# Hybrid stick-breaking attention, gated linear attention and convolutional feed-forward block

A Trainium2 kernel in Tile, and a series of changes to it. Each change is traced through the code, then its result is given.

The first phase normalises and transposes `x`, splits activations and weights into high and low F32R parts, and runs the input projections on TensorE; the gated linear recurrence, a generator, is interleaved with the q, k and v projections. The second phase computes stick-breaking attention per block and head with sigmoids on ScalarE and a reversed product scan on VectorE, while `ffn` runs the output projection, the causal convolution and the gated feed-forward. Intermediate results pass through DRAM tiles such as `qs`, `kvs`, `gvo` and `osc`. A loop over blocks advances the attention generator `later` between the yields of `ffn`, paced by `clock` and bounded below by `need`. Semaphores and slot waits come from the tracked reads and writes of each tile, so the order in which the code emits a write and a read decides what the read waits for.

## The reference

~~~python
import jax, jax.numpy as jnp
from jax import lax
import numpy as np
D_MODEL = 1024
BATCH = 1
SEQ = 2048
DEPTH = 1
SB_HEAD_DIM = 64
SB_WIDTH = D_MODEL // 2
SB_HEADS = SB_WIDTH // SB_HEAD_DIM
GLA_HEADS = 4
GLA_WIDTH = D_MODEL - SB_WIDTH
GLA_DV = GLA_WIDTH // GLA_HEADS
GLA_DK = GLA_DV // 2
GLA_KEY_WIDTH = GLA_HEADS * GLA_DK
GLA_GATE_RANK = 16
GLA_GATE_NORMALIZER = 16.0
GLA_CHUNK = 64
Q_BLOCK = 128
D_FF = 2816
CONV_WIDTH = 3
EPS = 1e-6
IN_SPLITS = (SB_WIDTH, SB_WIDTH, SB_WIDTH,
             GLA_KEY_WIDTH, GLA_KEY_WIDTH, GLA_WIDTH,
             GLA_GATE_RANK, GLA_WIDTH)
IN_COLS = sum(IN_SPLITS)
kernel_name = "hybrid_stickbreak_gla_convffn"
def rms_norm(x, g):
    xf = x.astype(jnp.float32)
    y = xf * lax.rsqrt(jnp.mean(xf * xf, axis=-1, keepdims=True) + EPS)
    return (y * g.astype(jnp.float32)).astype(x.dtype)
def head_rms_norm(o, g):
    B, H, S, d = o.shape
    of = o.astype(jnp.float32)
    of = of * lax.rsqrt(jnp.mean(of * of, axis=-1, keepdims=True) + EPS)
    of = jnp.transpose(of, (0, 2, 1, 3)).reshape(B, S, H * d)
    return (of * g.astype(jnp.float32)).astype(o.dtype)
def to_heads(t, n_heads):
    B, S, W = t.shape
    return jnp.transpose(t.reshape(B, S, n_heads, W // n_heads), (0, 2, 1, 3))
def stick_breaking_attention(q, k, v):
    B, H, S, d = q.shape
    scale = d ** -0.5
    outs = []
    for i in range(S // Q_BLOCK):
        q0 = i * Q_BLOCK
        kn = q0 + Q_BLOCK
        z = jnp.einsum('bhqd,bhkd->bhqk', q[:, :, q0:kn], k[:, :, :kn]).astype(jnp.float32) * scale
        t_idx = q0 + jnp.arange(Q_BLOCK)[:, None]
        s_idx = jnp.arange(kn)[None, :]
        strict = s_idx < t_idx
        log1m = jnp.where(strict, -jax.nn.softplus(z), 0.0)
        after = lax.cumsum(log1m, axis=3, reverse=True) - log1m
        w = jnp.where(strict, jnp.exp(jax.nn.log_sigmoid(z) + after), 0.0)
        outs.append(jnp.einsum('bhqk,bhkd->bhqd', w.astype(v.dtype), v[:, :, :kn]))
    return jnp.concatenate(outs, axis=2)
def gla_chunked(q, k, v, log_a):
    B, H, S, dk = q.shape
    dv = v.shape[-1]
    C = GLA_CHUNK
    N = S // C
    f32 = jnp.float32
    qf = q.astype(f32).reshape(B, H, N, C, dk) * (dk ** -0.5)
    kf = k.astype(f32).reshape(B, H, N, C, dk)
    vf = v.astype(f32).reshape(B, H, N, C, dv)
    b = jnp.cumsum(log_a.astype(f32).reshape(B, H, N, C, dk), axis=3)
    b_last = b[:, :, :, -1:, :]
    q_dec = qf * jnp.exp(b)
    k_inv = kf * jnp.exp(-b)
    k_end = kf * jnp.exp(b_last - b)
    causal = jnp.tril(jnp.ones((C, C), dtype=f32))
    attn = jnp.einsum('bhnik,bhnjk->bhnij', q_dec, k_inv) * causal
    o_intra = jnp.einsum('bhnij,bhnjv->bhniv', attn, vf)
    chunk_kv = jnp.einsum('bhnck,bhncv->bhnkv', k_end, vf)
    decay = jnp.exp(b_last[:, :, :, 0, :])
    def step(state, inp):
        kv_n, dec_n = inp
        return dec_n[..., None] * state + kv_n, state
    init = jnp.zeros((B, H, dk, dv), dtype=f32)
    _, prev = lax.scan(step, init, (jnp.moveaxis(chunk_kv, 2, 0), jnp.moveaxis(decay, 2, 0)))
    prev = jnp.moveaxis(prev, 0, 2)
    o_inter = jnp.einsum('bhnck,bhnkv->bhncv', q_dec, prev)
    return (o_intra + o_inter).reshape(B, H, S, dv).astype(v.dtype)
def causal_depthwise_conv(u, w, bias):
    S = u.shape[1]
    up = jnp.pad(u, ((0, 0), (CONV_WIDTH - 1, 0), (0, 0)))
    out = bias
    for tap in range(CONV_WIDTH):
        out = out + w[tap] * up[:, tap:tap + S]
    return out
def setup_inputs(seed: int = 0) -> dict:
    key = jax.random.key(seed)
    ks = jax.random.split(key, 16)
    nrm = lambda k, shape, s: jax.random.normal(k, shape, dtype=jnp.float32) * s
    gain = lambda k, shape: 1.0 + 0.02 * jax.random.normal(k, shape, dtype=jnp.float32)
    return {
        "x": nrm(ks[0], (BATCH, SEQ, D_MODEL), 1.0),
        "attn_norm_g": gain(ks[1], (DEPTH, D_MODEL)),
        "w_in": nrm(ks[2], (DEPTH, D_MODEL, IN_COLS), D_MODEL ** -0.5),
        "w_gate_up": nrm(ks[3], (DEPTH, GLA_GATE_RANK, GLA_KEY_WIDTH), GLA_GATE_RANK ** -0.5),
        "b_gate_up": nrm(ks[4], (DEPTH, GLA_KEY_WIDTH), 0.1),
        "sb_out_g": gain(ks[5], (DEPTH, SB_WIDTH)),
        "gla_out_g": gain(ks[6], (DEPTH, GLA_WIDTH)),
        "w_out": nrm(ks[7], (DEPTH, D_MODEL, D_MODEL), D_MODEL ** -0.5),
        "ffn_norm_g": gain(ks[8], (DEPTH, D_MODEL)),
        "w_ffn_up": nrm(ks[9], (DEPTH, D_MODEL, 2 * D_FF), D_MODEL ** -0.5),
        "conv_w": nrm(ks[10], (DEPTH, CONV_WIDTH, 2 * D_FF), CONV_WIDTH ** -0.5),
        "conv_b": nrm(ks[11], (DEPTH, 2 * D_FF), 0.01),
        "w_ffn_down": nrm(ks[12], (DEPTH, D_FF, D_MODEL), D_FF ** -0.5),
        "final_norm_g": gain(ks[13], (D_MODEL,)),
    }
def reference(x, attn_norm_g, w_in, w_gate_up, b_gate_up, sb_out_g, gla_out_g, w_out,
              ffn_norm_g, w_ffn_up, conv_w, conv_b, w_ffn_down, final_norm_g):
    offsets = list(np.cumsum(IN_SPLITS)[:-1])
    for l in range(DEPTH):
        h = rms_norm(x, attn_norm_g[l])
        proj = h @ w_in[l]
        sb_q, sb_k, sb_v, g_q, g_k, g_v, g_lr, g_og = jnp.split(proj, offsets, axis=-1)
        o_sb = stick_breaking_attention(to_heads(sb_q, SB_HEADS), to_heads(sb_k, SB_HEADS),
                                        to_heads(sb_v, SB_HEADS))
        o_sb = head_rms_norm(o_sb, sb_out_g[l])
        log_a = jax.nn.log_sigmoid((g_lr @ w_gate_up[l] + b_gate_up[l]).astype(jnp.float32)) / GLA_GATE_NORMALIZER
        o_gla = gla_chunked(to_heads(g_q, GLA_HEADS), to_heads(g_k, GLA_HEADS),
                            to_heads(g_v, GLA_HEADS), to_heads(log_a, GLA_HEADS))
        o_gla = head_rms_norm(o_gla, gla_out_g[l]) * jax.nn.silu(g_og)
        x = x + jnp.concatenate([o_sb, o_gla], axis=-1) @ w_out[l]
        h = rms_norm(x, ffn_norm_g[l])
        u = causal_depthwise_conv(h @ w_ffn_up[l], conv_w[l], conv_b[l])
        a, val = jnp.split(u, 2, axis=-1)
        x = x + (jax.nn.silu(a) * val) @ w_ffn_down[l]
    return rms_norm(x, final_norm_g)
_drawn_inputs = setup_inputs
def setup_inputs(seed=0):
    import zlib
    import numpy as np
    out = dict(_drawn_inputs(seed))
    spreads = {}
    factors = {'b_gate_up': 3.629,
     'sb_out_g': 4.625,
     'gla_out_g': 7.774,
     'ffn_norm_g': 4.874,
     'conv_b': 8.0,
     'final_norm_g': 2.743}
    for name, (base, spread) in spreads.items():
        noise = np.random.default_rng([zlib.crc32(name.encode()), seed]).standard_normal(out[name].shape)
        drawn = base * np.exp(spread * noise) if base else spread * noise
        out[name] = __import__('jax').numpy.asarray(drawn.astype(out[name].dtype))
    for name, factor in factors.items():
        out[name] = (out[name] * factor).astype(out[name].dtype)
    return out
~~~

## The kernel

This version passes the check below.

~~~python
from contextlib import ExitStack
import concourse.bass as bass
import concourse.tile as tile
from concourse import mybir
from concourse.masks import make_identity
from concourse._compat import with_exitstack
F32 = mybir.dt.float32
F32R = mybir.dt.float32r
AF = mybir.ActivationFunctionType
ALU = mybir.AluOpType
AX = mybir.AxisListType
PSUM = bass.MemoryType.PSUM
DRAM = bass.MemoryType.DRAM
P = 128
D = 1024
KT = D // P
S = 2048
NTOK = S // P
TB = 512
NB = S // TB
HD = 64
SBH = 8
SBW = 512
NPAIR = 2
C = 64
DFF = 2816
NCH = DFF // P
EPS = 1e-6
NEG = -1e30
OFF_Q, OFF_K, OFF_V, OFF_GQK, OFF_GV, OFF_LR, OFF_OG = 0, 512, 1024, 1536, 2048, 2560, 2576
GROUPS = (8, 7, 7)
@with_exitstack
def hybrid_block_kernel(ctx, tc, x, attn_norm_g, w_in, w_gate_up, b_gate_up, sb_out_g,
                        gla_out_g, w_out, ffn_norm_g, w_ffn_up, conv_w, conv_b,
                        w_ffn_down, final_norm_g, out):
    nc = tc.nc
    x = x[0]
    w_in, w_gate_up, w_out = w_in[0], w_gate_up[0], w_out[0]
    w_ffn_up, w_ffn_down = w_ffn_up[0], w_ffn_down[0]
    conv_w = conv_w[0]
    out = out[0]
    const = ctx.enter_context(tc.tile_pool(name="const", bufs=1))
    dram = ctx.enter_context(tc.tile_pool(name="dram", bufs=1, space=DRAM))
    ident = const.tile([P, P], F32, name="ident")
    make_identity(nc, ident)
    nhalf = const.tile([P, 4], F32, name="nhalf")
    nc.vector.memset(nhalf, -0.5)
    one = const.tile([P, 1], F32, name="one")
    nc.vector.memset(one, 1.0)
    bgate = const.tile([P, NPAIR], F32, name="bgate")
    nc.sync.dma_start(out=bgate, in_=b_gate_up.rearrange("o (j p) -> p (o j)", p=P))
    g_o = const.tile([P, KT], F32, name="g_o")
    nc.sync.dma_start(out=g_o[:, 0:4], in_=sb_out_g.rearrange("o (j p) -> p (o j)", p=P))
    nc.sync.dma_start(out=g_o[:, 4:8], in_=gla_out_g.rearrange("o (j p) -> p (o j)", p=P))
    dec = [const.tile([P, S // C], F32, name=f"dec{j}") for j in range(NPAIR)]
    qs = [[dram.tile([P, 2, TB], F32R, name=f"qs{h}_{b}") for b in range(NB)] for h in range(SBH)]
    kvs = [[dram.tile([P, 2, TB], F32R, name=f"kvs{h}_{b}") for b in range(NB)] for h in range(SBH)]
    gs = [[dram.tile([3, P, TB], F32, name=f"gs{j}_{b}") for b in range(NB)] for j in range(NPAIR)]
    gvo = [dram.tile([TB, 2, 512], F32, name=f"gvo{b}") for b in range(NB)]
    osc = [dram.tile([TB, D], F32, name=f"osc{b}") for b in range(NB)]
    def rstd_of(pool, ss, n, width, tag):
        ms = pool.tile([P, width], F32, tag=tag + "m", name=tag + "m")
        nc.gpsimd.tensor_scalar(out=ms, in0=ss, scalar1=1.0 / n, scalar2=EPS, op0=ALU.mult, op1=ALU.add)
        r = pool.tile([P, width], F32, tag=tag + "r", name=tag + "r")
        nc.gpsimd.tensor_tensor(out=r, in0=ms, in1=nhalf[:, :width], op=ALU.pow)
        return r
    def norm_rows(pool, src, gain, dst, tag):
        ss = pool.tile([P, 1], F32, tag=tag + "s", name=tag + "s")
        nc.scalar.activation(dst, src, AF.Square, accum_out=ss)
        r = rstd_of(pool, ss, D, 1, tag)
        nc.vector.scalar_tensor_tensor(out=dst, in0=src, scalar=r, in1=gain, op0=ALU.mult, op1=ALU.mult)
    def split_psum(hi, lo, ps, scale=None):
        if scale is None:
            nc.scalar.activation(hi, ps, AF.Copy)
            nc.vector.tensor_tensor(out=lo, in0=ps, in1=hi.bitcast(F32), op=ALU.subtract)
        else:
            nc.scalar.activation(hi, ps, AF.Identity, scale=scale)
            nc.vector.scalar_tensor_tensor(out=lo, in0=ps, scalar=scale, in1=hi.bitcast(F32),
                                           op0=ALU.mult, op1=ALU.subtract)
    def split_w(hi, lo, raw):
        nc.scalar.activation(hi, raw, AF.Copy)
        nc.gpsimd.tensor_tensor(out=lo, in0=raw, in1=hi.bitcast(F32), op=ALU.subtract)
    with ExitStack() as c1:
        hp = c1.enter_context(tc.tile_pool(name="hp", bufs=1))
        wp = c1.enter_context(tc.tile_pool(name="wp", bufs=8))
        wr = c1.enter_context(tc.tile_pool(name="wr", bufs=2))
        ev = c1.enter_context(tc.tile_pool(name="ev", bufs=2))
        pm = c1.enter_context(tc.tile_pool(name="pm", bufs=5, space=PSUM))
        pt = c1.enter_context(tc.tile_pool(name="pt", bufs=3, space=PSUM))
        hh = [hp.tile([P, KT, TB], F32R, name=f"hh{b}") for b in range(NB)]
        hl = [hp.tile([P, KT, TB], F32R, name=f"hl{b}") for b in range(NB)]
        wv = w_in.rearrange("(k p) c -> p k c", p=P)
        def load_chunk(off):
            his, los = [], []
            for k2 in range(KT // 2):
                raw = wr.tile([P, 2, 512], F32, tag="raw", name="raw")
                nc.sync.dma_start(out=raw, in_=wv[:, 2 * k2:2 * k2 + 2, off:off + 512])
                hi = wp.tile([P, 2, 512], F32R, tag="w", name="whi")
                lo = wp.tile([P, 2, 512], F32R, tag="w", name="wlo")
                split_w(hi, lo, raw)
                his += [hi[:, 0, :], hi[:, 1, :]]
                los += [lo[:, 0, :], lo[:, 1, :]]
            return his, los
        def mm_ps():
            return pm.tile([P, 512], F32, tag="mm", name="mm")
        def mm_feat(w, b, f):
            ps = mm_ps()
            whi, wlo = w
            fs = slice(f * P, (f + 1) * P)
            for k in range(KT):
                nc.tensor.matmul(ps, whi[k][:, fs], hh[b][:, k, :], start=(k == 0), stop=False)
                nc.tensor.matmul(ps, whi[k][:, fs], hl[b][:, k, :], start=False, stop=False)
                nc.tensor.matmul(ps, wlo[k][:, fs], hh[b][:, k, :], start=False, stop=(k == KT - 1))
            return ps
        def mm_tok(w, b, t):
            ps = mm_ps()
            whi, wlo = w
            ts = slice(t * P, (t + 1) * P)
            for k in range(KT):
                nc.tensor.matmul(ps, hh[b][:, k, ts], whi[k], start=(k == 0), stop=False)
                nc.tensor.matmul(ps, hh[b][:, k, ts], wlo[k], start=False, stop=False)
                nc.tensor.matmul(ps, hl[b][:, k, ts], whi[k], start=False, stop=(k == KT - 1))
            return ps
        def gv_block(w, b):
            for t in range(4):
                ps = mm_tok(w, b, t)
                gt = ev.tile([P, 512], F32, tag="gt", name="gt")
                nc.scalar.activation(gt, ps, AF.Copy)
                nc.sync.dma_start(out=gvo[b][t * P:(t + 1) * P, 0, :], in_=gt)
        with tc.tile_pool(name="xp", bufs=2) as xp, tc.tile_pool(name="sm", bufs=2) as sm:
            gat = xp.tile([P, D], F32, tag="gat", name="gat", bufs=1)
            nc.sync.dma_start(out=gat, in_=attn_norm_g.to_broadcast([P, D]))
            def prep(b):
                for t in range(4):
                    xt = xp.tile([P, D], F32, tag="xt", name="xt")
                    r0 = b * TB + t * P
                    nc.sync.dma_start(out=xt, in_=x[r0:r0 + P, :])
                    xn = xp.tile([P, D], F32, tag="xn", name="xn")
                    norm_rows(sm, xt, gat, xn, "n")
                    for k4 in range(2):
                        tp = pt.tile([P, 4, P], F32, tag="tp", name="tp")
                        for kk in range(4):
                            k = 4 * k4 + kk
                            nc.tensor.transpose(tp[:, kk, :], xn[:, k * P:(k + 1) * P], ident)
                        dh = hh[b][:, 4 * k4:4 * k4 + 4, t * P:(t + 1) * P]
                        dl = hl[b][:, 4 * k4:4 * k4 + 4, t * P:(t + 1) * P]
                        split_psum(dh, dl, tp)
            prep(0)
            w = load_chunk(OFF_GV)
            for b in range(NB):
                if b + 1 < NB:
                    prep(b + 1)
                gv_block(w, b)
        with tc.tile_pool(name="lr", bufs=2) as lp, tc.tile_pool(name="lc", bufs=1) as lc:
            lraw = lc.tile([P, KT, 16], F32, name="lraw")
            nc.sync.dma_start(out=lraw, in_=wv[:, :, OFF_LR:OFF_LR + 16])
            lw = lc.tile([P, KT, 2, 16], F32R, name="lw")
            split_w(lw[:, :, 0, :], lw[:, :, 1, :], lraw)
            gu = lc.tile([32, 256], F32, name="gu")
            nc.sync.dma_start(out=gu[0:16, :], in_=w_gate_up)
            nc.sync.dma_start(out=gu[16:32, :], in_=w_gate_up)
            mask = lc.tile([P, TB], F32, name="mask")
            nc.vector.memset(mask, 1.0)
            nc.vector.memset(mask.rearrange("p (n c) -> p n c", c=C)[:, :, 0:1], 0.0)
            w = load_chunk(OFF_GQK)
            for b in range(NB):
                pl = mm_ps()
                for k in range(KT):
                    lk = lw[:, k].rearrange("p l r -> p (l r)")
                    nc.tensor.matmul(pl[0:32, :], lk, hh[b][:, k, :], start=(k == 0), stop=False)
                    nc.tensor.matmul(pl[0:32, :], lk, hl[b][:, k, :], start=False, stop=(k == KT - 1))
                lr = lp.tile([32, TB], F32, tag="lr", name="lr", bufs=1)
                nc.scalar.activation(lr, pl[0:32, :], AF.Copy)
                for j in range(NPAIR):
                    pg = mm_ps()
                    nc.tensor.matmul(pg, gu[:, j * P:(j + 1) * P], lr, start=True, stop=True)
                    bj = bgate[:, j:j + 1]
                    e0 = lp.tile([P, TB], F32, tag="e0", name="e0")
                    nc.scalar.activation(e0, pg, AF.Abs, bias=bj)
                    nc.scalar.activation(e0, e0, AF.Exp, scale=-1.0)
                    nc.scalar.activation(e0, e0, AF.Ln, bias=one)
                    la = lp.tile([P, TB], F32, tag="la", name="la")
                    nc.vector.tensor_scalar(out=la, in0=pg, scalar1=bj, scalar2=0.0, op0=ALU.add, op1=ALU.min)
                    nc.vector.tensor_tensor(out=la, in0=la, in1=e0, op=ALU.subtract)
                    bc = lp.tile([P, TB], F32, tag="bc", name="bc")
                    nc.vector.tensor_tensor_scan(out=bc, data0=mask, data1=la, initial=0.0,
                                                 op0=ALU.mult, op1=ALU.add)
                    bcn = bc.rearrange("p (n c) -> p n c", c=C)
                    bl = la
                    nc.vector.tensor_tensor(out=bl.rearrange("p (n c) -> p n c", c=C),
                                            in0=bcn[:, :, C - 1:C].to_broadcast([P, TB // C, C]), in1=bcn,
                                            op=ALU.subtract)
                    eb = lp.tile([P, TB], F32, tag="eb", name="eb")
                    nc.scalar.activation(eb, bc, AF.Exp, scale=1.0 / 16)
                    en = e0
                    nc.scalar.activation(en, bc, AF.Exp, scale=-1.0 / 16)
                    ee = bl
                    nc.scalar.activation(ee, bl, AF.Exp, scale=1.0 / 16)
                    n0 = b * (TB // C)
                    nc.gpsimd.tensor_copy(out=dec[j][:, n0:n0 + TB // C],
                                          in_=eb.rearrange("p (n c) -> p n c", c=C)[:, :, C - 1])
                    pq = mm_feat(w, b, j)
                    nc.vector.scalar_tensor_tensor(out=eb, in0=pq, scalar=float(HD ** -0.5), in1=eb,
                                                   op0=ALU.mult, op1=ALU.mult)
                    nc.sync.dma_start(out=gs[j][b][0], in_=eb)
                    pk = mm_feat(w, b, 2 + j)
                    nc.vector.tensor_tensor(out=en, in0=pk, in1=en, op=ALU.mult)
                    nc.sync.dma_start(out=gs[j][b][1], in_=en)
                    nc.vector.tensor_tensor(out=ee, in0=pk, in1=ee, op=ALU.mult)
                    nc.sync.dma_start(out=gs[j][b][2], in_=ee)
        w = load_chunk(OFF_OG)
        for b in range(NB):
            for t in range(4):
                ps = mm_tok(w, b, t)
                gt = ev.tile([P, 512], F32, tag="gt", name="gt")
                nc.scalar.activation(gt, ps, AF.Sigmoid)
                nc.vector.tensor_tensor(out=gt, in0=ps, in1=gt, op=ALU.mult)
                nc.sync.dma_start(out=gvo[b][t * P:(t + 1) * P, 1, :], in_=gt)
        gl = c1.enter_context(tc.tile_pool(name="gl", bufs=2))
        gst = c1.enter_context(tc.tile_pool(name="gst", bufs=1))
        gmask = gst.tile([P, 2, P], F32, name="gmask")
        nc.vector.memset(gmask, 1.0)
        nc.gpsimd.affine_select(out=gmask, in_=gmask, pattern=[[0, 2], [1, P]], compare_op=ALU.is_ge,
                                fill=0.0, base=0, channel_multiplier=-1)
        nc.vector.memset(gmask[0:C, :, C:P], 0.0)
        sts = [[gst.tile([P, P], F32, name=f"S{j}_{i}") for i in range(3)] for j in range(NPAIR)]
        qbd = [gst.tile([P, 2, P], F32, name=f"qbd{i}") for i in range(3)]
        kTz = [gst.tile([P, 2, P], F32, name=f"kTz{i}") for i in range(2)]
        for zt in qbd + kTz + [sts[j][0] for j in range(NPAIR)]:
            nc.vector.memset(zt, 0.0)
        def gla():
            cnt = 0
            scur = [0, 0]
            for i in range(NB):
                for t in range(4):
                    gv = gl.tile([P, 2, 512], F32, tag="gv", name="gv")
                    nc.sync.dma_start(out=gv, in_=gvo[i][t * P:(t + 1) * P])
                    ts = slice(t * P, (t + 1) * P)
                    og = gl.tile([P, 4, P], F32, tag="og", name="og")
                    for j in range(NPAIR):
                        g3 = gl.tile([P, 2, P], F32, tag="g3", name="g3")
                        nc.sync.dma_start(out=g3, in_=gs[j][i][1:3, :, ts].rearrange("l p t -> p l t"))
                        ki, ke = g3[:, 0, :], g3[:, 1, :]
                        v2 = gv[:, 0, 2 * j * P:(2 * j + 2) * P]
                        qb = qbd[cnt % 3]
                        kT = kTz[cnt % 2]
                        cnt += 1
                        for a in range(2):
                            hs = slice(a * HD, (a + 1) * HD)
                            nc.sync.dma_start(out=qb[hs, a, :], in_=gs[j][i][0, hs, ts])
                        psa = pt.tile([P, 512], F32, tag="tp", name="psa")
                        nc.tensor.matmul(psa[:, 0:256], ki, qb.rearrange("p a q -> p (a q)"), start=True, stop=True)
                        nc.tensor.transpose(psa[:, 256:384], ke, ident)
                        am = gl.tile([P, 2, P], F32, tag="am", name="am")
                        nc.vector.tensor_tensor(out=am, in0=psa[:, 0:256].rearrange("p (a q) -> p a q", a=2),
                                                in1=gmask, op=ALU.mult)
                        for c in range(2):
                            rs = slice(c * C, (c + 1) * C)
                            nc.scalar.activation(kT[rs, c, :], psa[rs, 256:384], AF.Copy)
                        pkv = pt.tile([P, 2, 256], F32, tag="tp", name="pkv")
                        for c in range(2):
                            nc.tensor.matmul(pkv[:, c, :], kT[:, c, :], v2, start=True, stop=True)
                        s0 = sts[j][scur[j] % 3]
                        s1 = sts[j][(scur[j] + 1) % 3]
                        s2 = sts[j][(scur[j] + 2) % 3]
                        scur[j] += 2
                        n0 = i * (TB // C) + 2 * t
                        for c, (sa, sb) in enumerate(((s0, s1), (s1, s2))):
                            for a in range(2):
                                hs = slice(a * HD, (a + 1) * HD)
                                nc.vector.scalar_tensor_tensor(
                                    out=sb[hs, :], in0=sa[hs, :], scalar=dec[j][hs, n0 + c:n0 + c + 1],
                                    in1=pkv[hs, c, a * P:(a + 1) * P], op0=ALU.mult, op1=ALU.add)
                        po = pt.tile([P, 512], F32, tag="tp", name="po")
                        for a in range(2):
                            nc.tensor.matmul(po[:, a * P:(a + 1) * P], am[:, a, :], v2[:, a * P:(a + 1) * P],
                                             start=(a == 0), stop=False)
                        for c, sa in enumerate((s0, s1)):
                            for a in range(2):
                                nc.tensor.matmul(po[c * C:(c + 1) * C, a * P:(a + 1) * P],
                                                 qb[:, a, c * C:(c + 1) * C], sa, start=False, stop=(a == 1))
                        ss = gl.tile([P, 2], F32, tag="gss", name="gss")
                        jk = gl.tile([P, P], F32, tag="jk", name="jk")
                        for a in range(2):
                            nc.scalar.activation(jk, po[:, a * P:(a + 1) * P], AF.Square, accum_out=ss[:, a:a + 1])
                        r = rstd_of(gl, ss, P, 2, "gr")
                        for a in range(2):
                            f0 = (2 * j + a) * P
                            nc.vector.scalar_tensor_tensor(
                                out=og[:, 2 * j + a, :], in0=po[:, a * P:(a + 1) * P], scalar=r[:, a:a + 1],
                                in1=gv[:, 1, f0:f0 + P], op0=ALU.mult, op1=ALU.mult)
                        yield
                    nc.sync.dma_start(out=osc[i][ts, 512:1024], in_=og.rearrange("p f d -> p (f d)"))
        def qk_group(w, b, f, is_q):
            ps = mm_feat(w, b, f)
            t2 = ev.tile([P, 2, TB], F32R, tag="ev", name="qk")
            split_psum(t2[:, 0, :], t2[:, 1, :], ps)
            t2f = t2.bitcast(F32)
            for a in range(2):
                h = 2 * f + a
                src = t2f[a * HD:(a + 1) * HD]
                if is_q:
                    d0 = qs[h][b].bitcast(F32)
                    for l in range(2):
                        nc.sync.dma_start(out=d0[l * HD:(l + 1) * HD, 0, :], in_=src[:, l, :])
                        nc.sync.dma_start(out=d0[l * HD:(l + 1) * HD, 1, :], in_=src[:, 1 - l, :])
                else:
                    d0 = kvs[h][b].bitcast(F32)
                    for l in range(2):
                        nc.sync.dma_start(out=d0[l * HD:(l + 1) * HD, 0, :], in_=src[:, l, :])
        def v_group(w, b, t):
            ps = mm_tok(w, b, t)
            vt = ev.tile([P, SBH, 2, HD], F32R, tag="ev", name="vt")
            split_psum(vt[:, :, 0, :], vt[:, :, 1, :], ps.rearrange("p (h d) -> p h d", d=HD))
            vf = vt.bitcast(F32)
            for h in range(SBH):
                nc.sync.dma_start(out=kvs[h][b].bitcast(F32)[:, 1, t * P:(t + 1) * P],
                                  in_=vf[:, h].rearrange("p l d -> p (l d)"))
        gg = gla()
        n = 0
        for off in (OFF_Q, OFF_K, OFF_V):
            w = load_chunk(off)
            for b in range(NB):
                for f in range(4):
                    if off == OFF_V:
                        v_group(w, b, f)
                    else:
                        qk_group(w, b, f, off == OFF_Q)
                    n += 1
                    if n % 3:
                        next(gg, None)
        for _ in gg:
            pass
    cc = ctx.enter_context(tc.tile_pool(name="cc", bufs=1))
    xnp = ctx.enter_context(tc.tile_pool(name="xnp", bufs=1))
    wu = ctx.enter_context(tc.tile_pool(name="wu", bufs=2))
    wd = ctx.enter_context(tc.tile_pool(name="wd", bufs=3))
    gp = ctx.enter_context(tc.tile_pool(name="gp", bufs=8))
    cp = ctx.enter_context(tc.tile_pool(name="cp", bufs=2))
    sm = ctx.enter_context(tc.tile_pool(name="sm3", bufs=2))
    at = ctx.enter_context(tc.tile_pool(name="at", bufs=2))
    pc = ctx.enter_context(tc.tile_pool(name="pc", bufs=4, space=PSUM))
    pz = ctx.enter_context(tc.tile_pool(name="pz", bufs=2, space=PSUM))
    pt = ctx.enter_context(tc.tile_pool(name="ptb", bufs=1, space=PSUM))
    pa = ctx.enter_context(tc.tile_pool(name="pa", bufs=1, space=PSUM))
    mts = [cc.tile([P, TB + 1], F32, name=f"mt{i}") for i in range(2)]
    for m in mts:
        nc.vector.memset(m[:, TB:TB + 1], 1.0)
    identr = cc.tile([P, P], F32R, name="identr")
    nc.vector.tensor_copy(out=identr, in_=ident)
    mb0 = xnp.tile([P, P], F32, tag="xn", name="mb0")
    nc.vector.memset(mb0, 0.0)
    nc.gpsimd.affine_select(out=mb0, in_=mb0, pattern=[[-1, P]], compare_op=ALU.is_gt,
                            fill=NEG, base=0, channel_multiplier=1)
    mbias = cc.tile([P, P], F32R, name="mbias")
    nc.vector.tensor_copy(out=mbias, in_=mb0)
    gf = cc.tile([P, D], F32, name="gf")
    nc.sync.dma_start(out=gf, in_=ffn_norm_g.to_broadcast([P, D]))
    cw = cc.tile([P, 3, 2 * NCH], F32, name="cw")
    for k in range(3):
        nc.sync.dma_start(out=cw[:, k, :], in_=conv_w[k].rearrange("(n p) -> p n", p=P),
                          allow_slow_non_contiguous=True)
    cb = cc.tile([P, 2 * NCH], F32, name="cb")
    nc.sync.dma_start(out=cb, in_=conv_b.rearrange("o (n p) -> p (o n)", p=P), allow_slow_non_contiguous=True)
    halo = [cc.tile([P, 2 * NCH, 2], F32, name=f"halo{i}") for i in range(2)]
    hadd = cc.tile([P, 2 * NCH, 2], F32, name="hadd")
    htmp = cc.tile([P, 2 * NCH], F32, name="htmp")
    h2h = cc.tile([P, KT, TB], F32R, name="h2h")
    h2l = cc.tile([P, KT, TB], F32R, name="h2l")
    wuv = w_ffn_up.rearrange("(k p) (s c) -> p s k c", p=P, s=2)
    mcount = [0]
    def attention(i, h):
        qt = at.tile([P, 2, TB], F32R, tag="q", name="qt", bufs=1)
        nc.gpsimd.dma_start(out=qt, in_=qs[h][i])
        prev = [None] * 4
        state = {"acc": None}
        def weights(c):
            kt = at.tile([P, 2, TB], F32R, tag="kv", name="kt", bufs=3)
            nc.gpsimd.dma_start(out=kt, in_=kvs[h][c])
            wts = []
            for t in range(4):
                diag = c == i
                width = (t + 1) * P if diag else TB
                z = pz.tile([P, TB], F32, tag="z", name="z")
                for l in range(2):
                    nc.tensor.matmul(z[:, :width], qt[:, l, t * P:(t + 1) * P], kt[:, 0, :width],
                                     start=(l == 0), stop=(l == 1 and not diag))
                if diag:
                    nc.tensor.matmul(z[:, width - P:width], identr, mbias, start=False, stop=True)
                m = mts[mcount[0] % 2]
                mcount[0] += 1
                lo = TB - width
                nc.scalar.activation(m[:, lo:TB], z[:, :width], AF.Sigmoid, scale=-0.125)
                wt = at.tile([P, TB], F32, tag="wt", name="wt", bufs=8)
                nc.scalar.activation(wt[:, :width], z[:, :width], AF.Sigmoid, scale=0.125)
                pp = at.tile([P, TB + 1], F32, tag="pp", name="pp")
                init = 1.0 if prev[t] is None else prev[t]
                mr = m[:, lo:TB + 1][:, ::-1]
                nc.vector.tensor_tensor_scan(out=pp[:, lo:TB + 1][:, ::-1], data0=mr, data1=mr, initial=init,
                                             op0=ALU.mult, op1=ALU.bypass)
                if c > 0:
                    cy = at.tile([P, 1], F32, tag=f"cy{t}", name="cy")
                    nc.vector.tensor_copy(out=cy, in_=pp[:, lo:lo + 1])
                    prev[t] = cy
                eng = nc.gpsimd if t == 1 else nc.vector
                eng.tensor_tensor(out=wt[:, :width], in0=wt[:, :width], in1=pp[:, lo + 1:TB + 1], op=ALU.mult)
                wts.append(wt)
                yield None
            yield kt, wts
        def values(c, kt, wts):
            if state["acc"] is None:
                state["acc"] = pa.tile([P, TB], F32, tag="acc", name="acc")
            acc = state["acc"]
            for kb in range(4):
                j = kb if c == i else 0
                cs = slice(j * P, TB)
                tp = pt.tile([P, 4, P], F32, tag="tp", name="tp")
                for t in range(j, 4):
                    nc.tensor.transpose(tp[:, t, :], wts[t][:, kb * P:(kb + 1) * P], ident)
                tpf = tp.rearrange("p t q -> p (t q)")[:, cs]
                wh = at.tile([P, TB], F32R, tag="wh", name="wh")
                wl = at.tile([P, TB], F32R, tag="wl", name="wl")
                split_psum(wh[:, cs], wl[:, cs], tpf)
                last = c == 0 and kb == 3
                v = kt[:, 1, kb * P:(kb + 1) * P]
                nc.tensor.matmul(acc[:, cs], v, wh[:, cs], start=(c == i and kb == 0), stop=False)
                nc.tensor.matmul(acc[:, cs], v, wl[:, cs], start=False, stop=last)
                yield
            if c == 0:
                finish(acc)
        def finish(acc):
            asb = at.tile([P, TB], F32, tag="wt", name="asb", bufs=8)
            nc.scalar.activation(asb, acc, AF.Copy)
            tp = pt.tile([P, 4, P], F32, tag="tp", name="tp")
            for t in range(4):
                nc.tensor.transpose(tp[:, t, :], asb[:, t * P:(t + 1) * P], ident)
            oh = at.tile([P, 4, HD], F32, tag="oh", name="oh")
            nc.scalar.activation(oh, tp[:, :, HD:P], AF.Copy)
            nc.vector.tensor_tensor(out=oh, in0=tp[:, :, 0:HD], in1=oh, op=ALU.add)
            sq = at.tile([P, 4, HD], F32, tag="sq", name="sq", bufs=1)
            nc.gpsimd.tensor_tensor(out=sq, in0=oh, in1=oh, op=ALU.mult)
            ss = at.tile([P, 4], F32, tag="ss", name="ss")
            nc.vector.tensor_reduce(out=ss, in_=sq, axis=AX.X, op=ALU.add)
            r = rstd_of(at, ss, HD, 4, "sb")
            nc.vector.tensor_tensor(out=oh, in0=oh, in1=r.rearrange("p (t o) -> p t o", o=1).to_broadcast([P, 4, HD]),
                                    op=ALU.mult)
            nc.sync.dma_start(out=osc[i][:, h * HD:(h + 1) * HD].rearrange("(t p) d -> p t d", p=P), in_=oh)
        return weights, values
    def attention_steps(blocks):
        units = []
        for i in blocks:
            for h in range(SBH):
                units += [(i, h, c) for c in range(i, -1, -1)]
        ready = None
        fns = None
        for (i, h, c) in units:
            if c == i:
                fns = attention(i, h)
            wg = fns[0](c)
            vg = ready[0](*ready[1:]) if ready else iter(())
            for t in range(4):
                next(wg)
                next(vg, None)
                yield
            for _ in vg:
                pass
            kt, wts = next(wg)
            ready = (fns[1], c, kt, wts)
        for _ in ready[0](*ready[1:]):
            yield
    def accumulate(lhs, w_rows, x1):
        G = len(lhs)
        for n in range(2):
            ns = slice(n * 512, (n + 1) * 512)
            accs = [pc.tile([P, 512], F32, tag="c", name=f"d{t}") for t in range(4)]
            for ci in range(G):
                raw = wd.tile([P, 512], F32, tag="draw", name="draw", bufs=2)
                nc.sync.dma_start(out=raw, in_=w_rows[ci * P:(ci + 1) * P, ns])
                whi = wd.tile([P, 512], F32R, tag="dhi", name="dhi")
                wlo = wd.tile([P, 512], F32R, tag="dlo", name="dlo")
                split_w(whi, wlo, raw)
                gh, gw = lhs[ci]
                for t in range(4):
                    ts = slice(t * P, (t + 1) * P)
                    nc.tensor.matmul(accs[t], gh[:, ts], whi, start=(ci == 0), stop=False)
                    nc.tensor.matmul(accs[t], gh[:, ts], wlo, start=False, stop=False)
                    nc.tensor.matmul(accs[t], gw[:, ts], whi, start=False, stop=(ci == G - 1))
                yield 2.6
            for t in range(4):
                nc.vector.tensor_tensor(out=x1[:, t, ns], in0=accs[t], in1=x1[:, t, ns], op=ALU.add)
    def ffn(b):
        x1 = cc.tile([P, 4, D], F32, tag="x1", name="x1")
        nc.sync.dma_start(out=x1, in_=x[b * TB:(b + 1) * TB, :].rearrange("(t p) d -> p t d", p=P))
        def o_feat(f):
            ot = xnp.tile([P, 4, P], F32, tag="ot", name="ot", bufs=2)
            nc.sync.dma_start(out=ot, in_=osc[b][:, f * P:(f + 1) * P].rearrange("(t p) d -> p t d", p=P))
            tp = pc.tile([P, 4, P], F32, tag="c", name="tpo")
            for t in range(4):
                nc.tensor.transpose(tp[:, t, :], ot[:, t, :], ident)
            hi = gp.tile([P, TB], F32R, tag="gh", name="ohi")
            lo = gp.tile([P, TB], F32R, tag="gw", name="olo")
            split_psum(hi, lo, tp.rearrange("p t q -> p (t q)"), scale=g_o[:, f:f + 1])
            return hi, lo
        yield from accumulate([o_feat(f) for f in range(KT)], w_out, x1)
        for t in range(4):
            xn = xnp.tile([P, D], F32, tag="xn", name="xn2")
            norm_rows(sm, x1[:, t, :], gf, xn, "f")
            for k4 in range(2):
                tp = pc.tile([P, 4, P], F32, tag="c", name="tpu")
                for kk in range(4):
                    k = 4 * k4 + kk
                    nc.tensor.transpose(tp[:, kk, :], xn[:, k * P:(k + 1) * P], ident)
                ks4 = slice(4 * k4, 4 * k4 + 4)
                ts = slice(t * P, (t + 1) * P)
                split_psum(h2h[:, ks4, ts], h2l[:, ks4, ts], tp)
            yield 0.9
        hcur, hprev = halo[b % 2], halo[(b + 1) % 2]
        if b > 0:
            nc.vector.tensor_tensor(out=hadd[:, :, 0], in0=hprev[:, :, 0], in1=cw[:, 0, :], op=ALU.mult)
            nc.vector.tensor_tensor(out=htmp, in0=hprev[:, :, 1], in1=cw[:, 1, :], op=ALU.mult)
            nc.vector.tensor_tensor(out=hadd[:, :, 0], in0=hadd[:, :, 0], in1=htmp, op=ALU.add)
            nc.vector.tensor_tensor(out=hadd[:, :, 1], in0=hprev[:, :, 1], in1=cw[:, 0, :], op=ALU.mult)
        ch0 = 0
        for G in GROUPS:
            gts = []
            for c in range(ch0, ch0 + G):
                cs = []
                for s in range(2):
                    raw = wu.tile([P, KT, P], F32, tag="uraw", name="uraw")
                    nc.sync.dma_start(out=raw, in_=wuv[:, s, :, c * P:(c + 1) * P])
                    whi = wu.tile([P, KT, P], F32R, tag="uhi", name="uhi", bufs=3)
                    wlo = wu.tile([P, KT, P], F32R, tag="ulo", name="ulo", bufs=3)
                    split_w(whi, wlo, raw)
                    ps = pc.tile([P, TB], F32, tag="c", name="ups")
                    for k in range(KT):
                        nc.tensor.matmul(ps, whi[:, k, :], h2h[:, k, :], start=(k == 0), stop=False)
                        nc.tensor.matmul(ps, whi[:, k, :], h2l[:, k, :], start=False, stop=False)
                        nc.tensor.matmul(ps, wlo[:, k, :], h2h[:, k, :], start=False, stop=(k == KT - 1))
                        if k == KT // 2 - 1:
                            yield 2.6
                    n = s * NCH + c
                    ct = cp.tile([P, TB], F32, tag=f"c{s}", name="ct")
                    nc.scalar.activation(ct, ps, AF.Identity, bias=cb[:, n:n + 1], scale=cw[:, 2, n:n + 1])
                    if b + 1 < NB:
                        nc.scalar.activation(hcur[:, n, :], ps[:, TB - 2:TB], AF.Copy)
                    if b > 0:
                        nc.gpsimd.tensor_tensor(out=ct[:, 0:2], in0=ct[:, 0:2], in1=hadd[:, n, :], op=ALU.add)
                    nc.vector.scalar_tensor_tensor(out=ct[:, 1:TB], in0=ps[:, 0:TB - 1], scalar=cw[:, 1, n:n + 1],
                                                   in1=ct[:, 1:TB], op0=ALU.mult, op1=ALU.add)
                    nc.vector.scalar_tensor_tensor(out=ct[:, 2:TB], in0=ps[:, 0:TB - 2], scalar=cw[:, 0, n:n + 1],
                                                   in1=ct[:, 2:TB], op0=ALU.mult, op1=ALU.add)
                    cs.append(ct)
                    yield 2.6
                ca, cv = cs
                sg = cp.tile([P, TB], F32, tag="sg", name="sg")
                nc.scalar.activation(sg, ca, AF.Sigmoid)
                nc.vector.tensor_tensor(out=sg, in0=sg, in1=ca, op=ALU.mult)
                nc.vector.tensor_tensor(out=sg, in0=sg, in1=cv, op=ALU.mult)
                gh = gp.tile([P, TB], F32R, tag="gh", name="gh")
                gw = gp.tile([P, TB], F32R, tag="gw", name="gw")
                nc.scalar.activation(gh, sg, AF.Copy)
                nc.vector.tensor_tensor(out=gw, in0=sg, in1=gh.bitcast(F32), op=ALU.subtract)
                gts.append((gh, gw))
            yield from accumulate(gts, w_ffn_down[ch0 * P:(ch0 + G) * P, :], x1)
            ch0 += G
        gfin = wu.tile([P, D], F32, tag="uraw", name="gfin")
        nc.sync.dma_start(out=gfin, in_=final_norm_g.rearrange("(o d) -> o d", o=1).to_broadcast([P, D]))
        for t in range(4):
            yt = xnp.tile([P, D], F32, tag="xn", name="yt")
            norm_rows(sm, x1[:, t, :], gfin, yt, "f")
            r0 = b * TB + t * P
            nc.sync.dma_start(out=out[r0:r0 + P, :], in_=yt)
    for _ in attention_steps([0]):
        pass
    later = attention_steps([1, 2, 3])
    total_steps = 4 * SBH * (2 + 3 + 4)
    need = [0, 4 * SBH * 2 + 5, 4 * SBH * 5 + 5, total_steps + 5]
    done = 0
    span = 3 * 383.0
    clock = 0.0
    for b in range(NB):
        while done < need[b]:
            if next(later, "end") == "end":
                done = 10 ** 9
            done += 1
        for dt in ffn(b):
            clock += dt
            while done < total_steps + 5 and done < clock / span * (total_steps + 5):
                if next(later, "end") == "end":
                    done = 10 ** 9
                done += 1
_INS = ["x", "attn_norm_g", "w_in", "w_gate_up", "b_gate_up", "sb_out_g", "gla_out_g", "w_out",
        "ffn_norm_g", "w_ffn_up", "conv_w", "conv_b", "w_ffn_down", "final_norm_g"]
_OUTS = [((1, S, D), "float32")]
def kernel(**inputs):
    import numpy as _np
    import concourse.bacc as _bacc
    import concourse.tile as _tile
    from concourse import mybir as _mybir
    from concourse.bass_utils import run_bass_kernel_spmd as _run
    nc = _bacc.Bacc("TRN2", target_bir_lowering=False, num_devices=1)
    arrays, args = {}, []
    for name in _INS:
        a = _np.ascontiguousarray(inputs[name])
        arrays[f"in_{name}_dram"] = a
        args.append(nc.dram_tensor(f"in_{name}_dram", a.shape, _mybir.dt.from_np(a.dtype), kind="ExternalInput").ap())
    for i, (shape, dtype) in enumerate(_OUTS):
        dt = _mybir.dt.from_np(_np.dtype(dtype))
        args.append(nc.dram_tensor(f"out_{i}_dram", shape, dt, kind="ExternalOutput").ap())
    with _tile.TileContext(nc) as tc:
        hybrid_block_kernel(tc, *args)
    r = _run(nc, [arrays], core_ids=[0])
    return r.results[0]["out_0_dram"]
~~~

## The check

Each version is built for the chip and then run in the instruction-level simulator with its race detector on. The run must end, and the outputs must be finite and agree with the reference within bounds. A version can fail by a data race (a PSUM bank conflict among them), a semaphore race, a deadlock, NaN or inf, wrong values, a read of memory that it has not written, or a refusal by the build. The simulator fills memory that was never written with NaN and refuses most reads of bytes that still belong to an earlier tile. Tile gives a tile its slot at its first write; tiles of one tag take their slots in the order in which the code first writes them, while other ready work may be reordered; a deadlock over slots is found when the kernel is built.

## Change 1, to the kernel above

~~~diff
--- before.py
+++ after.py
@@ -348,7 +348,7 @@
         nc.vector.memset(m[:, TB:TB + 1], 1.0)
     identr = cc.tile([P, P], F32R, name="identr")
     nc.vector.tensor_copy(out=identr, in_=ident)
-    mb0 = xnp.tile([P, P], F32, tag="xn", name="mb0")
+    mb0 = cc.tile([P, P], F32, name="mb0")
     nc.vector.memset(mb0, 0.0)
     nc.gpsimd.affine_select(out=mb0, in_=mb0, pattern=[[-1, P]], compare_op=ALU.is_gt,
                             fill=NEG, base=0, channel_multiplier=1)
@@ -474,7 +474,7 @@
             ns = slice(n * 512, (n + 1) * 512)
             accs = [pc.tile([P, 512], F32, tag="c", name=f"d{t}") for t in range(4)]
             for ci in range(G):
-                raw = wd.tile([P, 512], F32, tag="draw", name="draw", bufs=2)
+                raw = wd.tile([P, 512], F32, tag="draw", name="draw")
                 nc.sync.dma_start(out=raw, in_=w_rows[ci * P:(ci + 1) * P, ns])
                 whi = wd.tile([P, 512], F32R, tag="dhi", name="dhi")
                 wlo = wd.tile([P, 512], F32R, tag="dlo", name="dlo")
@@ -563,7 +563,7 @@
                 gts.append((gh, gw))
             yield from accumulate(gts, w_ffn_down[ch0 * P:(ch0 + G) * P, :], x1)
             ch0 += G
-        gfin = wu.tile([P, D], F32, tag="uraw", name="gfin")
+        gfin = xnp.tile([P, D], F32, tag="gfin", name="gfin")
         nc.sync.dma_start(out=gfin, in_=final_norm_g.rearrange("(o d) -> o d", o=1).to_broadcast([P, D]))
         for t in range(4):
             yt = xnp.tile([P, D], F32, tag="xn", name="yt")
@@ -585,7 +585,7 @@
             done += 1
         for dt in ffn(b):
             clock += dt
-            while done < total_steps + 5 and done < clock / span * (total_steps + 5):
+            while done < total_steps + 4 and done < clock / span * (total_steps + 4):
                 if next(later, "end") == "end":
                     done = 10 ** 9
                 done += 1
~~~

The change moves `mb0` to `cc` and `gfin` to its own `xnp` tag, gives `draw` three slots, and lowers the interleaving loop's bound to `total_steps + 4`. Two things are to be checked: whether all pools open together in the second phase fit a partition of SBUF, and whether `later` is still advanced through its last `finish` before `ffn(3)` reads `osc[3]`.

When `at` is opened, `const`, `cc`, `xnp`, `wu`, `wd`, `gp`, `cp` and `sm3` are open; the first phase's pools closed with `c1`. With each tile rounded up to 32 bytes per partition, `const` takes 0.875 KiB, `wu` 32, `gp` 32, `cp` 12 and `sm3` 0.1875. `mb0` raises `cc` from 59 to 59.5, the tag `gfin` raises `xnp` from 8 to 12, and the third `draw` slot raises `wd` from 16 to 18. The sum is 166.5625 KiB.

The Trainium skill's page "SBUF — State Buffer" gives 224 KiB per partition less 16 for DMA descriptors, so no more than 41.4375 KiB remain. `at` needs 47.5: 16 for eight `wt`, 12 for three `kt`, 4 for `qt`, 8 for `wh` and `wl`, 7.5 for the rest.

`later` yields 288 + 4 = 292 times, and call 293 runs the last `finish`. `need[3]` is still `total_steps + 5` = 293, so the loop ahead of `ffn(3)` makes that call. The step count holds; the pool `at` has no room.

Verdict: the build refuses it.

Result: the version was refused by the build.

~~~text
ValueError: Not enough space for pool "at" with 47.5 kb per partition, max_allocated=0 in MemoryType.SB. There was 41.28125 kb per partition left
  Pool allocated at kernel.py:341
  line 611, in kernel: hybrid_block_kernel(tc, *args)
~~~

## Change 2, to the kernel above

This one passes the check and is taken as given; a later change starts from it.

~~~diff
--- before.py
+++ after.py
@@ -479,7 +479,9 @@
                 whi = wd.tile([P, 512], F32R, tag="dhi", name="dhi")
                 wlo = wd.tile([P, 512], F32R, tag="dlo", name="dlo")
                 split_w(whi, wlo, raw)
-                gh, gw = lhs[ci]
+                gh, gw = lhs[ci]() if callable(lhs[ci]) else lhs[ci]
+                if n == 0:
+                    lhs[ci] = (gh, gw)
                 for t in range(4):
                     ts = slice(t * P, (t + 1) * P)
                     nc.tensor.matmul(accs[t], gh[:, ts], whi, start=(ci == 0), stop=False)
~~~

## Change 3, on top of change 2

This one passes the check and is taken as given; a later change starts from it.

~~~diff
--- before.py
+++ after.py
@@ -494,16 +494,18 @@
         x1 = cc.tile([P, 4, D], F32, tag="x1", name="x1")
         nc.sync.dma_start(out=x1, in_=x[b * TB:(b + 1) * TB, :].rearrange("(t p) d -> p t d", p=P))
         def o_feat(f):
-            ot = xnp.tile([P, 4, P], F32, tag="ot", name="ot", bufs=2)
-            nc.sync.dma_start(out=ot, in_=osc[b][:, f * P:(f + 1) * P].rearrange("(t p) d -> p t d", p=P))
-            tp = pc.tile([P, 4, P], F32, tag="c", name="tpo")
-            for t in range(4):
-                nc.tensor.transpose(tp[:, t, :], ot[:, t, :], ident)
-            hi = gp.tile([P, TB], F32R, tag="gh", name="ohi")
-            lo = gp.tile([P, TB], F32R, tag="gw", name="olo")
-            split_psum(hi, lo, tp.rearrange("p t q -> p (t q)"), scale=g_o[:, f:f + 1])
-            return hi, lo
-        yield from accumulate([o_feat(f) for f in range(KT)], w_out, x1)
+            def make():
+                ot = xnp.tile([P, 4, P], F32, tag="ot", name="ot", bufs=2)
+                nc.sync.dma_start(out=ot, in_=osc[b][:, f * P:(f + 1) * P].rearrange("(t p) d -> p t d", p=P))
+                tp = pc.tile([P, 4, P], F32, tag="c", name="tpo")
+                for t in range(4):
+                    nc.tensor.transpose(tp[:, t, :], ot[:, t, :], ident)
+                hi = gp.tile([P, TB], F32R, tag="gh", name="ohi")
+                lo = gp.tile([P, TB], F32R, tag="gw", name="olo")
+                split_psum(hi, lo, tp.rearrange("p t q -> p (t q)"), scale=g_o[:, f:f + 1])
+                return hi, lo
+            return make
+        yield from accumulate([o_feat(f)() for f in range(KT)], w_out, x1)
         for t in range(4):
             xn = xnp.tile([P, D], F32, tag="xn", name="xn2")
             norm_rows(sm, x1[:, t, :], gf, xn, "f")
~~~

## Change 4, to the kernel above

~~~diff
--- before.py
+++ after.py
@@ -574,7 +574,7 @@
         pass
     later = attention_steps([1, 2, 3])
     total_steps = 4 * SBH * (2 + 3 + 4)
-    need = [0, 4 * SBH * 2 + 5, 4 * SBH * 5 + 5, total_steps + 5]
+    need = [0, 4 * SBH * 2 + 4, 4 * SBH * 5 + 4, total_steps + 4]
     done = 0
     span = 3 * 383.0
     clock = 0.0
~~~

The change lowers the last three entries of `need`, the attention steps required before each `ffn(b)`, by one. Two things are to be checked: whether the call that runs the last head's `finish` for block `b` is always made before `ffn(b)` reads `osc[b]`, and whether the clock-driven loop, with its bound of `total_steps + 5`, advances `later` far enough wherever `need` no longer does.

`attention_steps` yields four times per unit, and the `finish` of a head's last unit runs after the fourth yield of the unit that follows. Block 1 ends with unit 16, so its last `finish` runs in call 4·17 + 1 = 69; block 2 ends with unit 40, so call 165. Block 3 has four trailing yields after 288, so call 293. The new `need` is 0, 68, 164, 292: each of the last three stops one call short, and `need` alone no longer makes the call.

One `ffn` advances `clock` by 148·2.6 + 4·0.9 = 388.4, while `span` is 1149 and the loop's bound is 293. After `ffn(0)` the loop has run while `done` < 99.04, so `done` is 100, above 69. After `ffn(1)` the limit is 198.09 and `done` is 199, above 165. In `ffn(2)` `clock` reaches 1165.2, past `span`, so the bound of 293 governs and call 293 runs the final `finish`. Each `osc[b]` write is emitted before the read in `ffn(b)` and orders it.

Verdict: it passes the check.

Result: the version passed the check.

## Change 5, to the kernel above

~~~diff
--- before.py
+++ after.py
@@ -563,7 +563,7 @@
                 gts.append((gh, gw))
             yield from accumulate(gts, w_ffn_down[ch0 * P:(ch0 + G) * P, :], x1)
             ch0 += G
-        gfin = wu.tile([P, D], F32, tag="uraw", name="gfin")
+        gfin = xnp.tile([P, D], F32, tag="gfin", name="gfin")
         nc.sync.dma_start(out=gfin, in_=final_norm_g.rearrange("(o d) -> o d", o=1).to_broadcast([P, D]))
         for t in range(4):
             yt = xnp.tile([P, D], F32, tag="xn", name="yt")
~~~

The change allocates `gfin` from `xnp` under its own tag instead of sharing the `uraw` slots of `wu`. Two things are to be checked: whether the added `xnp` slot fits in a partition of SBUF beside every other pool open in the second phase, and whether the single `gfin` slot is reloaded for a later block only after that block's predecessor has finished its `norm_rows` reads.

`xnp` held tag `xn`, 4 KiB in one slot, and tag `ot`, two slots of 2 KiB. The tag `gfin` adds a [P, 1024] F32 tile, 4 KiB, so `xnp` takes 12 KiB. `wu` gives nothing back: its two `uraw` slots are sized by `raw`, [P, 8, 128] F32, also 4 KiB. With tiles rounded up to 32 bytes, `const` 0.875, `cc` 59, `xnp` 12, `wu` 32, `wd` 16, `gp` 32, `cp` 12 and `sm3` 0.1875 make 164.0625 KiB.

The Trainium skill's page "SBUF — State Buffer" leaves 208 KiB of a partition once the DMA descriptor scratch is taken, so at most 43.9375 KiB stay for `at`, the last SBUF pool. Its tags need 47.5: `wt` 16, `kv` 12, `q` 4, `wh` and `wl` 8, and 7.5 for `pp`, `oh`, `sq` and the small ones.

For the reload, each block's `gfin` is read by four `norm_rows` calls that stand ahead of the next block's load. The single slot is freed by those reads, so reuse is ordered. Space alone fails, at the pool `at`.

Verdict: the build refuses it.

Result: the version was refused by the build.

~~~text
ValueError: Not enough space for pool "at" with 47.5 kb per partition, max_allocated=0 in MemoryType.SB. There was 43.78125 kb per partition left
  Pool allocated at kernel.py:341
  line 611, in kernel: hybrid_block_kernel(tc, *args)
~~~

## Change 6, on top of change 4

~~~diff
--- before.py
+++ after.py
@@ -585,7 +585,7 @@
             done += 1
         for dt in ffn(b):
             clock += dt
-            while done < total_steps + 5 and done < clock / span * (total_steps + 5):
+            while done < total_steps + 4 and done < clock / span * (total_steps + 4):
                 if next(later, "end") == "end":
                     done = 10 ** 9
                 done += 1
~~~

The change lowers the bound of the clock-driven loop around `ffn` from `total_steps + 5` to `total_steps + 4`, in both conditions. Two things are to be checked: whether `later` is still resumed after its last yield so that the final `finish` writes its columns of `osc[3]` before `ffn(3)` reads them, and whether the slightly lower pacing still completes blocks 1 and 2 before their `ffn`.

`later` covers 8·(2 + 3 + 4) = 72 units with four yields each, 288, and then yields four more times for the last `values`. That is 292 yields. `values` calls `finish(acc)` only when resumed after its fourth yield, so the last head's `finish` runs in call 293, the one that ends the generator.

`done` counts calls. During `ffn(2)` `clock` passes `span`, and the loop stops when `done < total_steps + 4` fails, at 292. Before `ffn(3)` the test is `done < need[3]` with `need[3]` = 292, which is false; inside `ffn(3)` the bound of 292 is false as well. Call 293 is never made. Head 7 of block 3 has its sums in `acc`, but its copy to `osc[3][:, 448:512]` is never emitted.

The pacing of the other blocks holds: `done` is 99 after `ffn(0)`, against the 69 that block 1 needs, and 198 after `ffn(1)`, against 165. In `ffn(3)`, `o_feat(3)` loads columns 384 to 511 of `osc[3]`, and the upper 64 were never written in any of the 512 rows, so it reads NaN.

Verdict: it produces NaN or inf.

Result: the version produced NaN or inf.

~~~text
NonfiniteError: osc3_155 has 32768 nan elements, 50%
~~~

## Change 7, on top of change 3

~~~diff
--- before.py
+++ after.py
@@ -348,7 +348,7 @@
         nc.vector.memset(m[:, TB:TB + 1], 1.0)
     identr = cc.tile([P, P], F32R, name="identr")
     nc.vector.tensor_copy(out=identr, in_=ident)
-    mb0 = xnp.tile([P, P], F32, tag="xn", name="mb0")
+    mb0 = cc.tile([P, P], F32, name="mb0")
     nc.vector.memset(mb0, 0.0)
     nc.gpsimd.affine_select(out=mb0, in_=mb0, pattern=[[-1, P]], compare_op=ALU.is_gt,
                             fill=NEG, base=0, channel_multiplier=1)
@@ -479,9 +479,7 @@
                 whi = wd.tile([P, 512], F32R, tag="dhi", name="dhi")
                 wlo = wd.tile([P, 512], F32R, tag="dlo", name="dlo")
                 split_w(whi, wlo, raw)
-                gh, gw = lhs[ci]() if callable(lhs[ci]) else lhs[ci]
-                if n == 0:
-                    lhs[ci] = (gh, gw)
+                gh, gw = lhs[ci]
                 for t in range(4):
                     ts = slice(t * P, (t + 1) * P)
                     nc.tensor.matmul(accs[t], gh[:, ts], whi, start=(ci == 0), stop=False)
@@ -567,7 +565,7 @@
                 gts.append((gh, gw))
             yield from accumulate(gts, w_ffn_down[ch0 * P:(ch0 + G) * P, :], x1)
             ch0 += G
-        gfin = wu.tile([P, D], F32, tag="uraw", name="gfin")
+        gfin = xnp.tile([P, D], F32, tag="gfin", name="gfin")
         nc.sync.dma_start(out=gfin, in_=final_norm_g.rearrange("(o d) -> o d", o=1).to_broadcast([P, D]))
         for t in range(4):
             yt = xnp.tile([P, D], F32, tag="xn", name="yt")
~~~

The change moves `mb0` to `cc`, gives `gfin` its own tag in `xnp`, and makes `accumulate` read `gh, gw = lhs[ci]` directly. Two things are to be checked: whether every entry of each `lhs` list is already a tile pair when `accumulate` unpacks it, and whether the added `cc` and `xnp` space fits a partition of SBUF beside the other pools open then.

The entries of `lhs` come from `[o_feat(f)() for f in range(KT)]`, where the trailing call runs `make` and returns `hi, lo`, and from `gts.append((gh, gw))`. Both lists hold tuples of two tiles, so `gh, gw = lhs[ci]` unpacks in both passes over `n`.

For space, the pools open beside `at` are `const`, `cc`, `xnp`, `wu`, `wd`, `gp`, `cp` and `sm3`. `mb0` shared the 4 KiB `xn` slot of `xnp`; in `cc` it takes 0.5 KiB of its own, and `xn` stays 4 KiB because `xn2` and `yt` are that large, so `cc` is 59.5. Tag `gfin` adds 4 KiB to `xnp`, now 12, while `uraw` keeps two 4 KiB slots for `raw`. With `const` 0.875, `wu` 32, `wd` 16, `gp` 32, `cp` 12 and `sm3` 0.1875, the sum is 164.5625 KiB.

Of the 208 KiB of a partition left beside the DMA scratch, at most 43.4375 remain. `at` needs 47.5, of which `wt` takes 16, `kv` 12, and `wh` and `wl` 8. The pool `at` cannot be placed.

Verdict: the build refuses it.

Result: the version was refused by the build.

~~~text
ValueError: Not enough space for pool "at" with 47.5 kb per partition, max_allocated=0 in MemoryType.SB. There was 43.28125 kb per partition left
  Pool allocated at kernel.py:341
  line 613, in kernel: hybrid_block_kernel(tc, *args)
~~~
